# A change to a kernel

A Trainium2 kernel in raw Bass. Each change is traced through the code before it is run; then its result is given, and at the end why.

## The inputs

From the reference program:

~~~python
D_MODEL = 1024
BATCH = 1
SEQ = 128
DEPTH = 4
DEC_BATCH = 1
DEC_SEQ = 256
PAST_LEN = 128
GRID_W = 64
N_MIXERS = 3
N_LAYERS_DA = (DEPTH + 2) // 3
N_LAYERS_RWKV = (DEPTH + 1) // 3
N_LAYERS_SWA = DEPTH // 3
Q_BLOCK = 128
ROPE_BASE = 10000.0
NORM_EPS = 1e-6
D_FF = 4 * D_MODEL
NEG_INF = -1e30
DA_HEAD_DIM = 64
DA_HEADS = D_MODEL // (2 * DA_HEAD_DIM)
RWKV_HEAD = 64
RWKV_HEADS = D_MODEL // RWKV_HEAD
RWKV_DECAY_LORA = 64
RWKV_ICLR_LORA = 64
RWKV_GATE_LORA = 128
RWKV_GN_EPS = 64e-5
SWA_HEAD_DIM = 64
SWA_HEADS = D_MODEL // SWA_HEAD_DIM
SWA_KV_HEADS = SWA_HEADS // 4
SWA_GROUP = SWA_HEADS // SWA_KV_HEADS
WINDOW = 128
kernel_name = 'hybrid_diffusion_prefix_trunk_step'
f32 = jnp.float32
~~~

The reference program's inputs, by name, type and shape:

~~~text
x_prompt: float32 [1, 128, 1024]
x_sample: float32 [1, 256, 1024]
cache_da_k: float32 [1, 2, 128, 8, 128]
cache_da_v: float32 [1, 2, 128, 8, 128]
state_rwkv: float32 [1, 1, 2, 16, 64, 64]
cache_swa_k: float32 [1, 1, 128, 4, 64]
cache_swa_v: float32 [1, 1, 128, 4, 64]
c: float32 [1, 1024]
c_ctx: float32 [1024]
ada_w: float32 [4, 1024, 6144]
ada_b: float32 [4, 6144]
mlp_w1: float32 [4, 1024, 4096]
mlp_w2: float32 [4, 4096, 1024]
da_wqkv: float32 [2, 1024, 3072]
da_q_norm: float32 [2, 64]
da_k_norm: float32 [2, 64]
da_lambda: float32 [2, 4, 64]
da_subln: float32 [2, 128]
da_wo: float32 [2, 1024, 1024]
rwkv_mu: float32 [1, 6, 1024]
rwkv_wrkv: float32 [1, 3, 1024, 1024]
rwkv_w0: float32 [1, 2, 1024]
rwkv_w1: float32 [1, 2, 1024, 64]
rwkv_w2: float32 [1, 2, 64, 1024]
rwkv_a0: float32 [1, 2, 1024]
rwkv_a1: float32 [1, 2, 1024, 64]
rwkv_a2: float32 [1, 2, 64, 1024]
rwkv_g1: float32 [1, 1024, 128]
rwkv_g2: float32 [1, 128, 1024]
rwkv_k_k: float32 [1, 1024]
rwkv_k_a: float32 [1, 1024]
rwkv_r_k: float32 [1, 16, 64]
rwkv_ln_w: float32 [1, 1024]
rwkv_ln_b: float32 [1, 1024]
rwkv_wo: float32 [1, 1024, 1024]
swa_wqkv: float32 [1, 1024, 1536]
swa_q_norm: float32 [1, 64]
swa_k_norm: float32 [1, 64]
swa_sink: float32 [1, 16]
swa_wo: float32 [1, 1024, 1024]
~~~

## The kernel

This version passes the check below. Parts that the changes do not touch are left out, as marked.

~~~python
import math
from contextlib import ExitStack
import numpy as np
import concourse.bass as bass
from concourse import mybir
F32 = mybir.dt.float32
F32R = mybir.dt.float32r
ACT = mybir.ActivationFunctionType
ALU = mybir.AluOpType
AX_X = mybir.AxisListType.X
P = 128
D = 1024
KT = D // P
CTX, LAT, PAST = 128, 256, 128
TOK = CTX + LAT
# ... lines 16 to 21 left out
CH = 64
NCH = TOK // CH
LEVELS = 6
# ... lines 25 to 28 left out
SCALE = HD ** -0.5
GROUPS = ((0, slice(0, CTX)), (1, slice(CTX, TOK)))
SLAB = 256
SLOTS = 4
ADA_SLOTS = 3
ADA_UNITS = 6 * D // SLAB
# ... lines 35 to 41 stand in the diff
CONST_N = _at
def constants():
    c = np.zeros((P, CONST_N), np.float32)
    p = np.arange(P)[:, None]
    q = np.arange(P)[None, :]
    c[:, CONST_COLS["ident"]] = p == q
    c[:, CONST_COLS["blocks"]] = p // 64 == q // 64
    c[:, CONST_COLS["ones"]] = 1
    c[:, CONST_COLS["swap32"]] = p == (q ^ 32)
    c[:, CONST_COLS["swap64"]] = p == (q ^ 64)
    t = np.arange(LAT)
    n_freq = HD // 4
    inv = (np.float32(10000.0) ** (-np.arange(n_freq, dtype=np.float32) / n_freq)).astype(np.float32)
    ang = np.concatenate([(t // GRID_W).astype(np.float32)[:, None] * inv,
                          (t % GRID_W).astype(np.float32)[:, None] * inv], axis=1).astype(np.float32)
    d = np.arange(P) % HD
    c[:, CONST_COLS["cos"]] = np.cos(ang.astype(np.float64))[:, d % 32].T
    c[:, CONST_COLS["sin"]] = (np.sin(ang.astype(np.float64))[:, d % 32] * np.where(d < 32, -1, 1)).T
    band = np.zeros((P, 2, TOK))
    for b in range(2):
        far = np.abs(np.arange(LAT)[None, :] - (np.arange(P)[:, None] + b * P)) > 128
        band[:, b, :LAT][far] = NEG_INF
    c[:, CONST_COLS["band"]] = band.reshape(P, -1)
# ... lines 65 to 81 stand in the diff
    c[:, CONST_COLS["eps"]] = EPS
    c[:, CONST_COLS["gn_eps"]] = GN_EPS
    return c
def over(ap, n):
    return ap.unsqueeze(1).to_broadcast([ap.shape[0], n, ap.shape[1]])
def build(nc, I, O):
    ctx = ExitStack()
    with ctx:
# ... lines 90 to 92 left out
        def sem(name):
            if name not in sems:
                sems[name] = ctx.enter_context(nc.semaphore(name))
            return sems[name]
        const = sb("const", CONST_N)
# ... lines 98 to 104 stand in the diff
        slab = sb("slab", SLOTS, KT, SLAB)
        ada_slab = sb("ada_slab", ADA_SLOTS, KT, SLAB)
        mod = sb("mod", DEPTH, 48, 2)
        ada_b = sb("ada_b", DEPTH * 48)
        cond = sb("cond", KT, 2)
        rstd = sb("rstd", TOK)
# ... lines 111 to 117 stand in the diff
            v = psum[:, b, 0:n]
            return v if len(shape) == 1 else v.rearrange("p (a b) -> p a b", a=shape[0])
        class Carve:
            def __init__(self, of):
                self.at, self.of = 0, of
            def __call__(self, *shape):
                n = int(np.prod(shape))
# ... lines 125 to 138 left out
        class Link:
# ... lines 140 to 142 left out
            def __call__(self, ins):
                self.n += 1
                ins.then_inc(self.sem, 1)
# ... lines 146 to 165 left out
        def load_unit(sp, name, u):
# ... lines 167 to 170 left out
            sp.dma_start(slab[:, g % SLOTS], src(u)).then_inc(slab_ready[g % SLOTS], 16)
# ... lines 172 to 179 left out
        def has_slab(pe, u, it=0):
# ... lines 181 to 194 left out
        def ada_rows(act, layer, it, done, first, rows):
            act.wait_ge(sem(done), first + it * ADA_GROUP)
# ... lines 197 to 208 left out
        def ada_take(dve, layer, it):
# ... lines 210 to 214 left out
            for h in range(2):
                ins = nc.vector.tensor_tensor(dst[:, h], mod_cols(h).rearrange("p (s g) -> p s g", g=2),
                                              b[:, h].unsqueeze(2).to_broadcast([P, ADA_GROUP, 2]), ALU.add)
            ins.then_inc(sem("mod_step"), 1)
# ... lines 219 to 223 left out
        def norm_act(act, layer, half, out, upper=None):
# ... lines 225 to 231 left out
            for k in range(KT):
                act.wait_ge(sem("xn_ready"), b + k + 1)
                for g, t in GROUPS:
                    ins = nc.scalar.activation(out(k, g), hT[:, k, t], ACT.Identity,
                                               scale=mod[:, layer, (3 * half + 1) * KT + k, g:g + 1],
                                               bias=mod[:, layer, 3 * half * KT + k, g:g + 1])
                ins.then_inc(sem("h_ready"), 1)
                if upper is not None and k >= 1:
                    act.wait_ge(sem("h_ready"), b + k)
                    nc.scalar.activation(upper[:, 0, k - 1], hT[:, k - 1], ACT.Copy).then_inc(sem("h_hi"), 1)
            if upper is not None:
                act.wait_ge(sem("h_ready"), b + KT)
                nc.scalar.activation(upper[:, 0, KT - 1], hT[:, KT - 1], ACT.Copy).then_inc(sem("h_hi"), 1)
# ... lines 245 to 262 left out
        def residual(layer, half, n, acc):
            for g, t in GROUPS:
                gate = flat(mod[:, layer, bass.ds(n + (3 * half + 2) * KT, 1), g:g + 1])
                x = flat(xT[:, bass.ds(n, 1), t])
                ins = nc.vector.scalar_tensor_tensor(x, acc[:, t], gate, x, ALU.mult, ALU.add)
# ... lines 268 to 270 left out
        def setup(following, room):
# ... lines 272 to 278 left out
            def row(v):
# ... lines 280 to 406 left out
        def mlp(layer, following):
# ... lines 408 to 414 left out
            with nc.sbuf_tensor(f"parts{layer}", [P, 4 * KT * TOK + 6 * KT * SLAB + KT * CONDW], F32R) as parts, \
# ... lines 416 to 421 left out
                with nc.Block() as block:
                    @block.sync
                    def _(sp):
                        def quarter(i, last):
                            for r in range(UNITS):
                                if not (last and r >= SLOTS):
# ... lines 428 to 432 left out
                                    sp.dma_start(slab[:, slot], mlp_slab(layer, i + q, n)).then_inc(slab_ready[slot], 16)
# ... lines 434 to 479 left out
                    def _(act):
                        def hi(r, i):
# ... lines 482 to 484 left out
                            nc.scalar.activation(w[:, r % 2, 0], slab[:, g % SLOTS], ACT.Copy).then_inc(sem("hi_ready"), 1)
# ... lines 486 to 611 left out
                    nc.tensor.matmul(bank(2 + m % 2, TOK), K["blocks"], ws["sq"][:, m % 2], start=True, stop=True)\
# ... lines 613 to 619 left out
        def qk_act(act, start, n_tiles, ws):
            runs, hb = run_after[start - 1] if start else 0, base("head_sq")
            for n in range(n_tiles + 1):
                if n < n_tiles:
                    act.wait_ge(run_done, runs + n + 1)
                    start_at(act, "head_norm", hb + n - 1)
                    nc.scalar.activation(ws["raw"][:, n % 2], bank(n % 2, TOK), ACT.Copy).then_inc(acc_taken, 1)
# ... lines 627 to 630 left out
                if n >= 1:
# ... lines 632 to 634 left out
                    nc.scalar.activation(ws["rinv"][:, m % 2], bank(2 + m % 2, TOK), ACT.Sqrt, scale=1.0 / HD,
                                         bias=K["eps"]).then_inc(sem("head_std"), 1)
# ... lines 637 to 680 left out
        def turn_keys_act(act, k, kout, n):
            b = base("keys_turned")
            for i in range(2):
                act.wait_ge(sem("keys_turned"), b + i + 1)
                for q in range(0, n, 4):
# ... lines 686 to 689 left out
                    ins = nc.scalar.activation(dst, src, ACT.Copy)
            ins.then_inc(sem("kout_ready"), 1)
# ... lines 692 to 695 left out
        def da(layer, following, room):
# ... lines 697 to 748 left out
            with nc.Block() as block:
# ... lines 750 to 783 left out
                def _(dve):
                    link = Link(dve, "dve_step")
                    for i in range(N + 1):
                        if i < N:
                            n = P * len(keys(units[i][1])[1])
                            dve.wait_ge(sem("scores"), ub + i + 1)
                            for m in range(2):
                                ins = nc.vector.tensor_reduce(neg[:, i % 2, m:m + 1], bank(2 * (i % 2) + m, n), AX_X,
# ... lines 792 to 809 left out
                def _(act):
                    for i in range(N + 2):
# ... lines 812 to 826 left out
                        if i >= 2 and units[i - 2][1] == TT - 1:
                            h = units[i - 2][0]
                            act.wait_ge(sem("pv_done"), ub + i - 1)
                            nc.scalar.activation(o[:, h], bank(6 + h % 2, TOK), ACT.Copy).then_inc(sem("o_ready"), 1)
            add(unit=N, exp_done=2 * N)
            sb_ = base("o_sq")
            with nc.Block() as block:
# ... lines 834 to 845 left out
                def _(act):
                    for h in range(KT):
                        nc.scalar.activation(hT[:, h], o[:, h], ACT.Square).then_inc(sem("o_sq"), 1)
                    for h in range(KT):
                        act.wait_ge(sem("o_sum"), sb_ + h + 1)
                        start_at(act, "o_norm", sb_ + h - 1)
                        nc.scalar.activation(ws["rinv"][:, h % 2], bank(2 + h % 2, TOK), ACT.Sqrt, scale=1.0 / P,
                                             bias=K["eps"]).then_inc(sem("o_std"), 1)
# ... lines 854 to 868 left out
        def swa(layer, following, room):
# ... lines 870 to 886 left out
            with nc.Block() as block:
# ... lines 888 to 907 left out
                def _(act):
# ... lines 909 to 911 left out
                    act.dma_start(sink, I["swa_sink"][0:1].to_broadcast([P, 16])).then_inc(sem("cache_in"), 16)
# ... lines 913 to 934 left out
            with nc.Block() as block:
# ... lines 936 to 975 left out
                def _(dve):
                    link = Link(dve, "dve_step")
                    for i in range(N + 1):
                        if i < N:
# ... lines 980 to 984 left out
                            for m in range(2):
                                s = bank(2 * (i % 2) + m, n)
                                if t == 0:
                                    ins = nc.vector.tensor_scalar(probs[:, i % 2, m, 0:n], s, SCALE, None, ALU.mult)
                                else:
                                    ins = nc.vector.scalar_tensor_tensor(probs[:, i % 2, m], s, SCALE, band[:, t - 1],
# ... lines 991 to 996 left out
                        if i >= 1:
# ... lines 998 to 1003 left out
                            for m in range(2):
                                p = probs[:, u % 2, m, 0:n]
                                ins = nc.vector.tensor_scalar(p, p, inv[:, u % 2, m:m + 1], None, ALU.mult)
                            ins.then_inc(sem("pr_ready"), 1)
                    link.close()
                @block.scalar
                def _(act):
                    for i in range(N + 2):
# ... lines 1012 to 1028 left out
                        if i >= 2 and units[i - 2][1] == TT - 1:
                            h = units[i - 2][0]
                            act.wait_ge(sem("pv_done"), ub + i - 1)
                            nc.scalar.activation(o[:, h], bank(6 + h % 2, TOK), ACT.Copy).then_inc(sem("o_ready"), 1)
# ... lines 1033 to 1050 left out
        def step_loads(sp, j, stage_in):
# ... lines 1052 to 1054 left out
            else:
                sp.wait_ge(sem("proj"), j * 8)
                sp.wait_ge(sem("s0_turned"), j * 2)
            for i, w in enumerate((I["rwkv_w2"][0].rearrange("z r d -> (z r) d"),
                                   I["rwkv_a2"][0].rearrange("z r d -> (z r) d"), I["rwkv_g2"][0])):
                sp.dma_start(slab[:, 3, i, 0:P], w[:, bass.ds(j * P, P)]).then_inc(sem("l_in"), 16)
# ... lines 1061 to 1071 left out
        def rwkv(layer, following, room):
# ... lines 1073 to 1079 left out
            PADS = (0, CTX + 2)
            with nc.Block() as block:
                @block.gpsimd
                def _(pool):
                    for at in (0, CTX + 1, CTX + 2, PAD - 1):
                        ins = nc.gpsimd.memset(hP[:, :, at:at + 1], 0.0)
                    ins.then_inc(sem("pads_zero"), 1)
# ... lines 1087 to 1089 left out
                def _(act):
# ... lines 1091 to 1098 left out
                    for i, f in enumerate((ACT.Tanh, ACT.Copy, ACT.Sigmoid)):
                        ins = nc.scalar.activation(mids[:, i], bank(2 + i, TOK), f)
                    ins.then_inc(sem("tile_done"), 1)
                @block.vector
                def _(dve):
# ... lines 1104 to 1106 left out
                    for k in range(KT):
                        dve.wait_ge(sem("h_ready"), base("sq_ready") + k + 1)
                        d = delta[:, k % 2]
                        for g, t in GROUPS:
                            n = t.stop - t.start
                            ins = nc.vector.tensor_tensor(d[:, t], hP[:, k, PADS[g]:PADS[g] + n],
                                                          hP[:, k, PADS[g] + 2:PADS[g] + 2 + n], ALU.add)
                        link(ins)
                        for g, t in GROUPS:
                            n = t.stop - t.start
                            ins = nc.vector.scalar_tensor_tensor(d[:, t], d[:, t], 0.5, hP[:, k, PADS[g] + 1:PADS[g] + 1 + n],
# ... lines 1118 to 1121 left out
                        for m in (3, 4, 5, 0, 1, 2):
                            dst = xs[:, m, k] if m < 3 else mixed[:, k % 2, m - 3]
                            for g, t in GROUPS:
                                n = t.stop - t.start
                                ins = nc.vector.scalar_tensor_tensor(
                                    dst[:, t], d[:, t], vecs[:, (V_MU + m) * KT + k:(V_MU + m) * KT + k + 1],
                                    hP[:, k, PADS[g] + 1:PADS[g] + 1 + n], ALU.mult, ALU.add)
                            if m == 5:
                                ins.then_inc(sem("mix_ready"), 1)
# ... lines 1131 to 1146 left out
            spare = Carve(ada_slab[:, :, :, :].rearrange("p s k n -> p (s k n)"))
# ... lines 1148 to 1150 left out
            decay, rate, kd = c(2, TOK), c(2, TOK), c(2, TOK)
            cum = c(2, TOK)
            pp, pi = c(2, NCH, CH + 1), c(2, TOK)
# ... lines 1154 to 1160 stand in the diff
            def own(ap):
                return ap.rearrange("p (c t) -> p c t", c=NCH)
# ... lines 1163 to 1169 stand in the diff
            class Step:
                def __init__(self, eng, j):
                    self.eng, self.j, self.made = eng, j, {}
                def wait(self, name, k, back=0):
                    v = self.j * PER[name] + (k + START.get(name, 0) - back * PER[name])
                    self.eng.wait_ge(sem(name), v)
                def inc(self, name, ins):
                    self.made[name] = self.made.get(name, 0) + 1
                    ins.then_inc(sem(name), 1)
                def link(self, name, ins):
                    self.inc(name, ins)
                    self.wait(name, self.made[name])
                def close(self):
                    for n, m in self.made.items():
                        assert m == PER[n], (n, m, PER[n])
            START = {"tile_done": 1}
            PER["dstep"], PER["pstep"] = DSTEPS, PSTEPS
            def chunks(z, s):
                lat = (0, CTX // CH + s if z == 0 else NCH - 1 - s)
                return [lat] + ([(1, s if z == 0 else CTX // CH - 1 - s)] if s < 2 else [])
            def half(z, s):
                cp = s % 2 if z == 0 else 1 - s % 2
                return slice(CH * cp, CH * cp + CH)
            idx = [(hh, tt) for hh in range(2) for tt in range(TT)]
            with nc.Block() as block:
                @block.sync
                def _(sp):
# ... lines 1197 to 1203 stand in the diff
                    for j in range(KT):
                        st = Step(pe, j)
                        st.wait("tile_done", 0)
                        st.wait("l_in", 48)
                        for i, (kind, z, b) in enumerate(((0, 0, 2), (0, 1, 5), (1, 0, 3), (1, 1, 6), (2, 0, 7))):
                            r = slice(0, P) if kind == 2 else slice(64 * z, 64 * z + 64)
                            st.inc("proj", nc.tensor.matmul(bank(b, TOK), slab[r, 3, kind, 0:P], mids[r, kind],
                                                            start=True, stop=True))
                        st.wait("w_in", 48)
                        for m, b in ((1, 1), (0, 0)):
                            for k in range(KT):
                                mm = nc.tensor.matmul(bank(b, TOK), slab[:, m, k, 0:P], xs[:, m, k],
                                                      start=k == 0, stop=k == KT - 1)
                            st.inc("proj", mm)
                        for t in range(TT):
                            for k in range(KT):
                                mm = nc.tensor.matmul(bank(4, TT, P)[:, t], xs[:, 2, k, t * P:(t + 1) * P],
                                                      slab[:, 2, k, 0:P], start=k == 0, stop=k == KT - 1)
                        st.inc("proj", mm)
                        st.wait("state_in", 64)
                        for z in range(2):
                            st.wait("raw", 4)
                            st.inc("s0_turned", nc.tensor.transpose(bank((2, 6)[z], P), stage_in[:, z], K["ident"]))
                        st.wait("kk_sq", 1)
                        st.wait("raw", 5)
                        st.inc("kk_sum", nc.tensor.matmul(bank(1, TOK), K["blocks"], sq, start=True, stop=True))
# ... lines 1230 to 1233 left out
                        for z in range(2):
# ... lines 1235 to 1241 left out
                            for half_, (name, src, b) in enumerate((("prod1", bT, 0), ("prod2", kTil, 2))):
                                if half_:
                                    st.wait("kt_ready", z + 1)
                                for hh in range(2):
                                    r = slice(64 * hh, 64 * hh + 64)
                                    for ch in range(NCH):
                                        q = slice(CH * (ch % 2), CH * (ch % 2) + CH)
                                        at = (ch // 2) * P
                                        mm = nc.tensor.matmul(psum[q, 4 * z + b + hh, at:at + P],
                                                              src[r, z, ch * CH:(ch + 1) * CH],
# ... lines 1252 to 1254 left out
                        for z in range(2):
                            st.wait("lb_ready", z + 1)
                            for hh in range(2):
                                r = slice(64 * hh, 64 * hh + 64)
                                for ch in range(NCH):
                                    q = slice(CH * (ch % 2), CH * (ch % 2) + CH)
                                    at = (ch // 2) * CH
                                    mm = nc.tensor.matmul(psum[q, 4 * z + hh, at:at + CH], AR[r, z, ch, 0],
                                                          bT[r, z, ch * CH:(ch + 1) * CH], start=True, stop=True)
                            st.inc("low", mm)
                        for z in range(2):
                            st.wait("mc_ready", z + 1)
                            for i, src in enumerate((bT, kTil)):
                                for t in range(TT):
                                    mm = nc.tensor.transpose(bank(4 * z + 2 + i, TT, P)[:, t],
                                                             src[:, z, t * P:(t + 1) * P], K["ident"])
                            st.inc("tok_turned", mm)
                        for n in range(1, LEVELS):
                            for z in range(2):
                                m = 2 * (n - 1) + z + 1
                                if n == 1:
                                    st.wait("t_ready", z + 1)
                                    st.wait("tt_ready", z + 1)
# ... lines 1278 to 1303 stand in the diff
                            for z in range(2):
                                q = half(z, s)
                                st.wait("x_ready", 9 + z)
# ... lines 1307 to 1309 left out
                                for stream, ch in chunks(z, s):
                                    at = stream * P
                                    nc.tensor.matmul(psum[q, 4 * z, at:at + P], AR[:, z, ch, 0], S[:, z, stream],
                                                     start=True, stop=False)
                                    for hh in range(2):
                                        mm = nc.tensor.matmul(psum[q, 4 * z, at + 64 * hh:at + 64 * hh + 64],
                                                              MC[q, z, 3 * hh + ch // 2, 0:CH],
# ... lines 1317 to 1319 left out
                            for z in range(2):
                                q = half(z, s)
                                st.wait("r_in", 2 * s + z + 1)
                                st.wait("inv_ready", 9 + z)
                                if s:
                                    st.wait("u_in", 2 * (s - 1) + z + 1)
                                for stream, ch in chunks(z, s):
                                    for hh in range(2):
                                        at = stream * P + 64 * hh
                                        mm = nc.tensor.matmul(psum[q, 4 * z + 1, at:at + 64],
# ... lines 1330 to 1332 left out
                            for z in range(2):
                                q = half(z, s)
                                st.wait("u_in", 2 * s + z + 1)
                                for stream, ch in chunks(z, s):
# ... lines 1337 to 1339 left out
                                    for hh in range(2):
                                        r = slice(64 * hh, 64 * hh + 64)
                                        a2 = stream * P + 64 * hh
                                        nc.tensor.matmul(psum[r, 4 * z + 3, at:at + CH], U[q, z, a2:a2 + 64],
                                                         LB[q, z, 3 * hh + t, CH:2 * CH], start=False, stop=False)
                                        mm = nc.tensor.matmul(psum[r, 4 * z + 3, at:at + CH],
                                                              vtok[q, t, 64 * hh:64 * hh + 64],
                                                              MC[q, z, 3 * hh + t, CH:2 * CH], start=False,
                                                              stop=True)
                                    if s < 3:
                                        a2 = stream * P
                                        nc.tensor.matmul(psum[:, 4 * z + 2, a2:a2 + P], tok[q, z, 0, t],
                                                         U[q, z, a2:a2 + P], start=True, stop=False)
                                        mm = nc.tensor.matmul(psum[:, 4 * z + 2, a2:a2 + P], tok[q, z, 1, t],
# ... lines 1354 to 1356 left out
                        st.inc("mean", nc.tensor.matmul(bank(0, TOK), K["blocks"], yT, start=True, stop=True))
                        st.wait("bonus_in", 1)
                        st.inc("bonus_sum", nc.tensor.matmul(bank(4, TOK), K["blocks"], bonus, start=True, stop=True))
                        st.wait("s_new", 6)
                        for z in range(2):
                            mm = nc.tensor.transpose(bank(2, 2, P)[:, z], S[:, z, 1], K["ident"])
                        st.inc("fin_turned", mm)
                        st.wait("yc_sq", 1)
                        st.inc("var", nc.tensor.matmul(bank(1, TOK), K["blocks"], sq, start=True, stop=True))
                        st.close()
# ... lines 1367 to 1372 stand in the diff
                        st.wait("pj", 1)
                        for i, (dst, v, b) in enumerate(((decay, V_W0, 2), (decay, V_W0, 5), (rate, V_A0, 3), (rate, V_A0, 6))):
                            z = i % 2
                            st.wait("proj", i + 1)
                            st.inc("raw", nc.scalar.activation(dst[:, z], bank(b, TOK), ACT.Sigmoid,
                                                               bias=par[:, v + z:v + z + 1]))
                        st.wait("proj", 6)
                        st.inc("kk_sq", nc.scalar.activation(sq, bank(1, TOK), ACT.Square, scale=par[:, V_KK:V_KK + 1]))
                        st.inc("raw", nc.scalar.activation(kT, bank(1, TOK), ACT.Copy))
                        st.inc("raw", nc.scalar.activation(gT, bank(7, TOK), ACT.Copy))
                        st.wait("proj", 7)
                        st.inc("raw", nc.scalar.activation(rT, bank(0, TOK), ACT.Copy))
                        for z in range(2):
                            st.wait("scan", z + 1)
                            st.inc("powers", nc.scalar.activation(pp[:, z, :, 1 - z:CH + 1 - z], own(cum[:, z]), ACT.Exp,
# ... lines 1388 to 1391 left out
                        st.wait("proj", 8)
                        st.inc("raw", nc.scalar.activation(vtok.rearrange("p t c -> p (t c)"), bank(4, TOK), ACT.Copy))
                        for z in range(2):
                            st.wait("s0_turned", z + 1)
                            st.inc("s0_ready", nc.scalar.activation(S[:, z, 0], bank((2, 6)[z], P), ACT.Copy))
                        st.wait("v_turned", 1)
                        st.inc("raw", nc.scalar.activation(vT, bank(0, TOK), ACT.Copy))
                        for z in range(2):
                            st.wait("tok_turned", z + 1)
                            st.inc("tok_ready", nc.scalar.activation(
                                tok[:, z].rearrange("p a t c -> p a (t c)"), psum[:, 4 * z + 2:4 * z + 4, 0:TOK], ACT.Copy))
                        for n in range(1, LEVELS):
                            for z in range(2):
                                m = 2 * (n - 1) + z + 1
                                st.wait("x_done", m)
                                if n > 1:
# ... lines 1408 to 1413 stand in the diff
                                n = P * len(chunks(z, s))
                                st.wait("r_done", 2 * s + z + 1)
                                if s:
                                    st.wait("u_done", 2 * (s - 1) + z + 1)
                                st.inc("r_in", nc.scalar.activation(R[q, z, 0:n], psum[q, 4 * z, 0:n], ACT.Copy))
                            for z in range(2):
# ... lines 1420 to 1424 left out
                                st.inc("u_in", nc.scalar.activation(U[q, z, 0:n], psum[q, 4 * z + 1, 0:n], ACT.Copy))
                        st.wait("s_done", 8)
                        st.inc("y_sum", nc.scalar.activation(yT, bank(3, TOK), ACT.Copy))
# ... lines 1428 to 1430 left out
                        st.inc("fin_ready", nc.scalar.activation(stage_out.rearrange("p z c -> p (z c)"), bank(2, 2 * P),
                                                                 ACT.Copy))
                        st.wait("var", 1)
                        st.inc("gn_std", nc.scalar.activation(inv, bank(1, TOK), ACT.Sqrt, scale=1.0 / HD,
                                                              bias=K["gn_eps"]))
                        st.close()
                        act.wait_ge(sem("fin_ready"), j + 1)
                        for z in range(2):
                            for hh in range(2):
                                r = slice(64 * hh, 64 * hh + 64)
                                act.dma_start(flat3(O["new_state_rwkv"][0, 0, z, bass.ds(j * 2 + hh, 1)]),
                                              stage_out[r, z, r]).then_inc(sem("state_out"), 16)
                        act.wait_ge(sem("state_out"), j * 64 + 64)
# ... lines 1444 to 1449 stand in the diff
                        st.wait("tile_done", 0)
                        st.link("pstep", nc.gpsimd.tensor_copy(par[:, 0:15], vec3[:, :, bass.ds(j, 1)].rearrange("p v k -> p (v k)")))
                        st.inc("pj", nc.gpsimd.tensor_scalar(par[:, V_1KA:V_1KA + 1], par[:, V_KA:V_KA + 1], -1.0, 1.0,
# ... lines 1453 to 1458 left out
                        st.wait("raw", 7)
                        for z in range(2):
                            st.wait("powers", 2 * z + 1)
# ... lines 1462 to 1480 stand in the diff
                        st.close()
                @block.vector
                def _(dve):
                    for j in range(KT):
                        st = Step(dve, j)
                        def link(ins):
                            st.link("dstep", ins)
                        st.wait("pj", 1)
                        for z in range(2):
                            st.wait("raw", z + 1)
                            rev = slice(None) if z == 0 else slice(None, None, -1)
                            st.inc("scan", nc.vector.tensor_tensor_scan(cum[:, z, rev], K["restart"], decay[:, z, rev], 0.0,
# ... lines 1493 to 1503 left out
                        for z in range(2):
# ... lines 1505 to 1507 left out
                            before = pp[:, z, :, 0:CH] if z == 0 else pp[:, z, :, 1:CH + 1]
# ... lines 1509 to 1512 left out
                        for z in range(2):
                            for name, dst, b, prod in (("lb_ready", LB, 0, "prod1"), ("mc_ready", MC, 2, "prod2")):
                                st.wait(prod, z + 1)
                                src = psum[:, 4 * z + b:4 * z + b + 2, 0:TOK].rearrange("p h (t c) -> p h t c", t=TT)
                                m = causal[:, z].unsqueeze(1).unsqueeze(1).to_broadcast([P, 2, TT, 2 * CH])
                                st.inc(name, nc.vector.tensor_tensor(
                                    dst[:, z].rearrange("p (h t) c -> p h t c", h=2), src, m, ALU.mult))
                        for z in range(2):
                            st.wait("low", z + 1)
                            src = psum[:, 4 * z:4 * z + 2, 0:TT * CH].rearrange("p h (t c) -> p h t c", t=TT)
                            m = first[:, z].unsqueeze(1).unsqueeze(1).to_broadcast([P, 2, TT, CH])
# ... lines 1524 to 1541 stand in the diff
                                cs = chunks(z, s)
                                end = CH if z == 0 else 0
                                for stream, ch in cs:
                                    pc = pp[:, z, ch, end:end + 1]
                                    ins = nc.vector.scalar_tensor_tensor(fresh[:, z, stream], psum[:, 4 * z + 2, stream * P:(stream + 1) * P],
                                                                         pc, K["blocks"], ALU.mult, ALU.mult)
                                link(ins)
                                for stream, ch in cs:
                                    pc = pp[:, z, ch, end:end + 1]
                                    ins = nc.vector.scalar_tensor_tensor(S[:, z, stream], S[:, z, stream], pc, fresh[:, z, stream],
                                                                         ALU.mult, ALU.add)
                                st.inc("s_new", ins)
# ... lines 1554 to 1640 left out
    I = {n[3:]: nc.dram_tensor(n, a.shape, mybir.dt.from_np(a.dtype), kind="ExternalInput").ap()
         for n, a in arrays.items()}
# ... lines 1643 to 1646 left out
~~~

## The check

Each version is built for the chip and then run in the instruction-level simulator with its race detector on. The run must end, and the outputs must be finite and agree with the reference within bounds. A version can fail by a data race, a semaphore race, a deadlock, NaN or inf, wrong values, a read of memory that it has not written, or a refusal by the build. The simulator fills memory that was never written with NaN and refuses most reads of bytes that still belong to an earlier tile. The race detector takes semaphore waits and drains, with what follows from them, as order. Queue order serves between TensorE's matmuls and transposes, except in the row-tile case below; on another engine it does not order a compute instruction's write after an earlier compute instruction's read, whatever the distance. It also counts as data races, when nothing orders them, two engines on one PSUM bank and 32-partition quadrant, reads included; two matmuls from different row tiles of one tiling mode into one bank and quadrant; and two Pool instructions in which different Q7 cores both read or both write the same 16 partitions, the cores being counted from each operand's start partition. A wait on an engine's compute instruction covers its earlier compute instructions. Most reads of SBUF or PSUM bytes last written under another tensor's name are refused, padding included.

## Change 1, to the kernel above

~~~diff
--- before.py
+++ after.py
@@ -35,7 +35,7 @@
 CONST_COLS = {}
 _at = 0
 for _name, _n in (("ident", P), ("blocks", P), ("ones", P), ("swap32", P), ("swap64", P), ("cos", LAT), ("sin", LAT),
-                  ("band", 2 * TOK), ("eye64", 64), ("first", 2 * 64), ("levels", 2 * LEVELS * 64),
+                  ("band", 2 * TOK), ("eye64", 64), ("first", 2 * 64), ("pairs", 2 * 64), ("levels", 2 * (LEVELS - 1) * 128),
                   ("causal", 2 * 128), ("add_parts", 12), ("restart", TOK), ("eps", 1), ("gn_eps", 1)):
     CONST_COLS[_name] = slice(_at, _at + _n)
     _at += _n
@@ -65,17 +65,20 @@
     r = np.arange(P)[:, None] % 64
     s = np.arange(64)[None, :]
     c[:, CONST_COLS["eye64"]] = r == s
-    first, levels, causal = np.zeros((P, 2, 64)), np.zeros((P, 2, LEVELS, 64)), np.zeros((P, 2, 2, 64))
+    first, causal, levels = np.zeros((P, 2, 64)), np.zeros((P, 2, 2, 64)), np.zeros((P, 2, LEVELS, 2, 64))
     for z in range(2):
         row, col = (r, s) if z == 0 else (63 - r, 63 - s)
         first[:, z] = (row // 2 == col // 2) & (row > col)
         for n in range(LEVELS):
             w = 1 << n
-            levels[:, z, n] = (row // (2 * w) == col // (2 * w)) & (row // w < col // w)
+            mask = (row // (2 * w) == col // (2 * w)) & (row // w < col // w)
+            levels[:64, z, n, 0] = mask[:64]
+            levels[64:, z, n, 1] = mask[64:]
         causal[:, z, 0] = row < col
         causal[:, z, 1] = row <= col
     c[:, CONST_COLS["first"]] = first.reshape(P, -1)
-    c[:, CONST_COLS["levels"]] = levels.reshape(P, -1)
+    c[:, CONST_COLS["pairs"]] = (levels[:, :, 0, 0] + levels[:, :, 0, 1]).reshape(P, -1)
+    c[:, CONST_COLS["levels"]] = levels[:, :, 1:].reshape(P, -1)
     c[:, CONST_COLS["causal"]] = causal.reshape(P, -1)
     c[:, CONST_COLS["add_parts"]] = (p < 24) & (p // 4 == q[:, :12] // 2) & (p % 2 == q[:, :12] % 2)
     c[:, CONST_COLS["restart"]] = (np.arange(TOK) % CH != 0)[None, :]
@@ -98,7 +101,8 @@
         K = {n: const[:, s] for n, s in CONST_COLS.items()}
         band = K["band"].rearrange("p (b t) -> p b t", b=2)
         first = K["first"].rearrange("p (z t) -> p z t", z=2)
-        levels = K["levels"].rearrange("p (z n t) -> p z n t", z=2, n=LEVELS)
+        pairs = K["pairs"].rearrange("p (z t) -> p z t", z=2)
+        levels = K["levels"].rearrange("p (z n t) -> p z n t", z=2, n=LEVELS - 1)
         causal = K["causal"].rearrange("p (z t) -> p z t", z=2)
         xT = sb("xT", KT, TOK)
         hT = sb("hT", KT, TOK)
@@ -111,7 +115,7 @@
         small = sb("small", 8)
         vecs = sb("vecs", 120)
         lam = sb("lam", 8)
-        ROOM = 27900
+        ROOM = 27260
         psum = ctx.enter_context(nc.psum_tensor("psum", [P, 8, 512], F32))
         def bank(b, *shape):
             n = int(np.prod(shape))
@@ -1154,7 +1158,9 @@
             AR, bT, kTil = c(2, NCH, 2, CH), c(2, TOK), c(2, TOK)
             LB, MC = spare(2, 6, 2 * CH), spare(2, 6, 2 * CH)
             T, TTr, X = c(2, 6, CH), c(2, 6, CH), c(2, 6, CH)
-            LM = spare(2, 2, 6, CH)
+            LM = spare(2, 6, P)
+            TTr2 = [slab[:, z, 0:6, P:2 * P] for z in range(2)]
+            X2 = [slab[:, 2 + z, 0:6, P:2 * P] for z in range(2)]
             tok = spare(2, 2, TT, P)
             R, U = c(2, 2 * P), c(2, 2 * P)
             fresh = c(2, 2, P)
@@ -1163,7 +1169,7 @@
             PER = dict(raw=9, tile_done=1, proj=8, pj=1, kk_sum=1, kk_sq=1, kk_std=1, kk_max=1, v_turned=1, s0_turned=2,
                        s0_ready=2, scan=2, powers=4, ar_ready=2, r_ready=2, bt_ready=2, kt_ready=2, kd_ready=2,
                        prod1=2, prod2=2, low=2, lb_ready=2, mc_ready=2, t_ready=2, tt_ready=2, lm_ready=10,
-                       x_done=10, x_ready=10, inv_done=10, inv_ready=10, tok_turned=2, tok_ready=2,
+                       x_done=10, x_ready=10, x2_ready=10, inv_done=10, inv_ready=10, ttr2_ready=8, tok_turned=2, tok_ready=2,
                        r_done=8, r_in=8, u_done=8, u_in=8, s_done=8, s_new=6, y_in=1, y_sum=1, mean=1, yc=1, yc_sq=1,
                        var=1, gn_std=1, bonus_in=1, bonus_sum=1, fin_turned=1, fin_ready=1, zero=1, bb=2,
                        state_in=64, state_out=64, w_in=48, l_in=48, dstep=0, pstep=0)
@@ -1197,7 +1203,7 @@
                     sp.wait_ge(sem("proj"), PER["proj"])
                     for j in range(1, KT):
                         step_loads(sp, j, stage_in)
-                    sp.wait_ge(sem("proj"), KT * PER["proj"])
+                    sp.wait_ge(sem("inv_done"), KT * PER["inv_done"])
                     load_first(sp, f"wo{layer}")
                 @block.tensor
                 def _(pe):
@@ -1278,26 +1284,26 @@
                                 else:
                                     st.wait("inv_ready", m - 2)
                                     st.wait("x_ready", m - 2)
+                                    st.wait("x2_ready", m - 2)
                                 st.wait("lm_ready", m)
                                 for i in range(6):
-                                    for cp in range(2):
-                                        q = slice(CH * cp, CH * cp + CH)
-                                        mm = nc.tensor.matmul(psum[q, 4 * z, i * CH:(i + 1) * CH], LM[q, z, n % 2, i],
-                                                              T[q, z, i], start=True, stop=True)
+                                    mm = nc.tensor.matmul(psum[:, 4 * z, i * CH:(i + 1) * CH], LM[:, z, i],
+                                                          T[:, z, i], start=True, stop=True)
                                 st.inc("x_done", mm)
                             for z in range(2):
                                 m = 2 * (n - 1) + z + 1
                                 st.wait("x_ready", m)
                                 if n == 1:
                                     st.wait("tok_ready", z + 1)
+                                if n < LEVELS - 1:
+                                    st.wait("ttr2_ready", m)
+                                    for i in range(6):
+                                        nc.tensor.matmul(psum[:, 4 * z + 2, i * CH:(i + 1) * CH], TTr2[z][:, i],
+                                                         X[:, z, i], start=True, stop=True)
+                                st.wait("x2_ready", m)
                                 for i in range(6):
-                                    for cp in range(2):
-                                        q = slice(CH * cp, CH * cp + CH)
-                                        if n < LEVELS - 1:
-                                            nc.tensor.matmul(psum[q, 4 * z + 2, i * CH:(i + 1) * CH], TTr[q, z, i],
-                                                             X[q, z, i], start=True, stop=True)
-                                        mm = nc.tensor.matmul(psum[q, 4 * z + 1, i * CH:(i + 1) * CH], X[q, z, i],
-                                                              TTr[q, z, i], start=True, stop=True)
+                                    mm = nc.tensor.matmul(psum[:, 4 * z + 1, i * CH:(i + 1) * CH], X2[z][:, i],
+                                                          TTr[:, z, i], start=True, stop=True)
                                 st.inc("inv_done", mm)
                         new = [0, 0]
                         for s in range(4):
@@ -1367,6 +1373,7 @@
                 @block.scalar
                 def _(act):
                     act.wait_ge(sem("ends_one"), 1)
+                    act.wait_ge(sem("blocks_zero"), 4)
                     for j in range(KT):
                         st = Step(act, j)
                         st.wait("tile_done", 0)
@@ -1408,6 +1415,10 @@
                                     st.wait("inv_done", m - 2)
                                 st.inc("x_ready", nc.scalar.activation(X[:, z].rearrange("p i t -> p (i t)"),
                                                                        bank(4 * z, TOK), ACT.Copy))
+                                for q in (slice(0, CH), slice(CH, P)):
+                                    ins = nc.scalar.activation(X2[z][q, :, q], psum[q, 4 * z, 0:TOK].rearrange(
+                                        "p (i t) -> p i t", i=6), ACT.Copy)
+                                st.inc("x2_ready", ins)
                         for s in range(4):
                             for z in range(2):
                                 q = half(z, s)
@@ -1444,6 +1455,8 @@
                 @block.gpsimd
                 def _(pool):
                     nc.gpsimd.memset(pp, 1.0).then_inc(sem("ends_one"), 1)
+                    for blocks in (*TTr2, *X2):
+                        nc.gpsimd.memset(blocks, 0.0).then_inc(sem("blocks_zero"), 1)
                     vec3 = vecs[:, :].rearrange("p (v k) -> p v k", k=KT)
                     for j in range(KT):
                         st = Step(pool, j)
@@ -1462,19 +1475,22 @@
                             st.inc("r_ready", nc.gpsimd.tensor_tensor(AR[:, z, :, 1], own(rT), pp[:, z, :, 1 - z:CH + 1 - z],
                                                                       ALU.mult))
                         eye = over(K["eye64"], 6)
+                        def level(n, z):
+                            st.inc("lm_ready", nc.gpsimd.tensor_tensor(
+                                LM[:, z].rearrange("p i (h t) -> p i h t", h=2),
+                                LB[:, z, :, 0:CH].unsqueeze(2).to_broadcast([P, 6, 2, CH]),
+                                levels[:, z, n - 1].rearrange("p (h t) -> p h t", h=2).unsqueeze(1)
+                                .to_broadcast([P, 6, 2, CH]), ALU.mult))
                         for z in range(2):
                             st.wait("lb_ready", z + 1)
-                            st.link("pstep", nc.gpsimd.tensor_tensor(TTr[:, z], LB[:, z, :, 0:CH], over(levels[:, z, 0], 6),
+                            st.link("pstep", nc.gpsimd.tensor_tensor(TTr[:, z], LB[:, z, :, 0:CH], over(pairs[:, z], 6),
                                                                      ALU.mult))
                             st.inc("tt_ready", nc.gpsimd.tensor_tensor(TTr[:, z], TTr[:, z], eye, ALU.add))
-                            st.inc("lm_ready", nc.gpsimd.tensor_tensor(LM[:, z, 1], LB[:, z, :, 0:CH],
-                                                                       over(levels[:, z, 1], 6), ALU.mult))
+                            level(1, z)
                         for n in range(2, LEVELS):
                             for z in range(2):
-                                if n >= 3:
-                                    st.wait("x_done", 2 * (n - 3) + z + 1)
-                                st.inc("lm_ready", nc.gpsimd.tensor_tensor(LM[:, z, n % 2], LB[:, z, :, 0:CH],
-                                                                           over(levels[:, z, n], 6), ALU.mult))
+                                st.wait("x_done", 2 * (n - 2) + z + 1)
+                                level(n, z)
                         st.link("pstep", nc.gpsimd.tensor_tensor(bonus, kd[:, 0], kd[:, 1], ALU.add))
                         st.link("pstep", nc.gpsimd.tensor_tensor(bonus, bonus, rT, ALU.mult))
                         st.inc("bonus_in", nc.gpsimd.tensor_scalar(bonus, bonus, par[:, V_RK:V_RK + 1], None, ALU.mult))
@@ -1524,18 +1540,26 @@
                             link(nc.vector.tensor_tensor(T[:, z].rearrange("p (h t) c -> p h t c", h=2), src, m, ALU.mult))
                             st.inc("t_ready", nc.vector.tensor_tensor(T[:, z], T[:, z], over(K["eye64"], 6), ALU.add))
                         st.wait("t_ready", 2)
+                        def blocks_of_t(z):
+                            for q in (slice(0, CH), slice(CH, P)):
+                                ins = nc.vector.tensor_copy(TTr2[z][q, :, q], TTr[q, z])
+                            st.inc("ttr2_ready", ins)
+                        for z in range(2):
+                            st.wait("tt_ready", z + 1)
+                            blocks_of_t(z)
                         for n in range(1, LEVELS):
                             for z in range(2):
                                 st.wait("inv_done", 2 * (n - 1) + z + 1)
-                                if n == 1:
-                                    st.wait("tt_ready", z + 1)
-                                else:
+                                if n > 1:
                                     st.wait("inv_ready", 2 * (n - 2) + z + 1)
                                 if n < LEVELS - 1:
                                     t = T[:, z].rearrange("p i t -> p (i t)")
                                     nc.vector.tensor_tensor(t, bank(4 * z + 2, TOK), t, ALU.add)
                                 t = TTr[:, z].rearrange("p i t -> p (i t)")
                                 st.inc("inv_ready", nc.vector.tensor_tensor(t, bank(4 * z + 1, TOK), t, ALU.add))
+                                if n < LEVELS - 2:
+                                    st.wait("inv_ready", 2 * (n - 1) + z + 1)
+                                    blocks_of_t(z)
                         for s in range(3):
                             for z in range(2):
                                 st.wait("s_done", 2 * s + z + 1)
~~~

### Trace

1. Hunks in order.
- `CONST_COLS`: "levels" goes from 2*6*64 = 768 to 2*5*128 = 1280 columns, and "pairs" adds 128.
- `constants()`: `levels` becomes [P,2,6,2,64], split by partition half.
- Views: `pairs` is added, and `levels` is viewed with n=5.
- `ROOM`: 27900 to 27260.
- Buffers: `LM` becomes spare(2,6,P). `TTr2` and `X2` alias slab slots 0-1 and 2-3, k 0:6, columns 128:256.
- `PER`: x2_ready=10, ttr2_ready=8.
- sync: `load_first` waits on inv_done.
- PE: 64-row matmul pairs become full 128-row matmuls on banks 4z, 4z+1, 4z+2.
- ACT: waits blocks_zero 4 and writes X2.
- Pool: four memsets, `level(n, z)`, and a tighter x_done wait.
- DVE: `blocks_of_t` copies TTr into TTr2.

2. Space. Constants grow by 128 + 1280 - 768 = 640 words. Old shared words: const 3534, xT and hT 6144, slab 8192, ada_slab 6144, mod 384, ada_b 192, cond 16, rstd 384, small/vecs/lam 136, which is 25126. With ROOM 27900 that makes 53026 words = 212104 bytes. The Trainium skill's SBUF page gives about 208 KiB usable, or about 212,800, leaving about 700 bytes. The new total is 25766 + 27260 = 53026, unchanged. The spare carve holds LB 1536, MC 1536, LM 1536 and tok 1536, which is 6144 = 3*8*256, exactly full as before. Whether the rwkv carve needs more than 27260, and whether the `mlp` tensors fit beside 640 more words, depends on lines left out.

3. Mask shapes. `levels[:64, z, n, 0]` and `levels[64:, z, n, 1]` make block-diagonal masks. "pairs" is [P,2,64], the sum of both halves at n=0, hence the old level 0. `levels[:, :, 1:]` is 2*5*128 = 1280 columns, and `level` indexes n-1 for n = 1..5, so 0..4. Its three operands are [P,6,2,64], three free dimensions, all in SBUF and starting at partition 0. That suits Pool, and all Pool operands count cores from the same start.

4. Matmul algebra. LM[:, z, i] is 128 by 128 with zeros off the two 64-blocks, so `LM.T @ T` gives the two old half products on partitions 0-63 and 64-127. The same holds for `TTr2.T @ X` and `X2.T @ TTr`. Outputs are 6*64 = 384 fp32 columns, inside one bank, each with start=True. The array has a single row tile at K=128, so no pair of row tiles shares the bank among these matmuls.

5. Who writes the off-diagonal zeros? Pool memsets all four [P,6,128] views once. ACT has `act.wait_ge(sem("blocks_zero"), 4)`, and only four increments exist; `N_LAYERS_RWKV` is (4+1)//3 = 1, so one pass. DVE has no blocks_zero wait. Is its copy unordered against the memset? Its `st.wait("tt_ready", z + 1)` waits on a later Pool instruction, which covers the memsets. PE reaches TTr2 through ttr2_ready and X2 through x2_ready.

6. Do loads overwrite the zeros? The printed `step_loads` line writes `slab[:, 3, i, 0:P]`, and every PE weight read uses 0:P, so columns 128:256 are apart. The remaining load lines are omitted. `load_first` writes whole slots, and its wait is now inv_done 8*10 = 80, the last X2 read. The last TTr2 read is earlier on PE, and so are the proj reads of 0:P.

7. LM, single buffer. Level 1 increments lm_ready to 1, 2. For n=2, z=0 Pool waits x_done 1, the level-1 reader; n=5, z=1 waits 2*3+2 = 8, level 4. PE waits lm_ready m = 2(n-1)+z+1, up to 10. Can this cycle? x_done 1 needs lm_ready 1, not 3, so it cannot. In the next step `lb_ready` follows PE products issued after the previous x_done.

8. ACT and bank 4z. x_ready is incremented before the two X2 reads of bank 4z. Could PE overwrite the bank after x_ready alone? At level n+1 PE also has `st.wait("x2_ready", m - 2)`. After level 5 the recurrence writes bank 4z with `st.wait("x_ready", 9 + z)`; PE has already passed `st.wait("x2_ready", m)` with m = 9, 10 before its inverse matmuls. X2 itself is rewritten only after inv_done m-2. In the next step, x_done comes after the old inverse matmuls on PE.

9. TTr2 counts. Initial copies give ttr2_ready 1, 2; n = 1, 2, 3 (`n < LEVELS - 2`) give 3..8. PE waits m for n = 1..4, so 1..8. For n=2, z=0 it waits 3, the copy made after level 1. `st.wait("inv_ready", 2 * (n - 1) + z + 1)` precedes each such copy, so DVE does not read its own unfinished TTr. TTr2 is overwritten after inv_done of the same level, whose PE reads precede it.

10. TTr write after read on DVE. The copy reads TTr, and the next level's add writes it; the check does not accept DVE queue order here. The add waits inv_done 2n+z+1, and PE reached that only after ttr2_ready for that level, which the copy increments. At level 5 no new copy exists, and the level-4 chain covers the last one. The first copy of each pair is covered by the second's increment.

11. Banks 4z+1 and 4z+2. PE passes inv_ready m-2 before each new level, which DVE raises after reading both banks (bank 4z+2 earlier in its queue). At n=1, `tok_ready` and `t_ready` release their former readers. Moving the tt_ready waits ahead of the DVE level loop keeps Pool's TTr write ordered: Pool's path to tt_ready needs only lb_ready and earlier signals, all raised before this point on DVE.

12. Counts asserted in `close`: x2_ready 5*2 = 10, ttr2_ready 2+6 = 8, lm_ready 2+8 = 10; the pstep and dstep links are unchanged in number. The ACT outputs and DVE copies go to SBUF at start partitions 0 and 64, matching their sources.

13. No fault is established. The riskiest new access is the second ACT read of bank 4z after x_ready; PE's x2_ready wait closes it. The risk left is in omitted lines, the carve against 27260 and the `mlp` space above all. The forecast is a pass.

Verdict before the run: it passes the check (chance of passing: 82 in 100).

### Result

The version passed the check.

## Why change 1 passed

A near version failed with a data race:

~~~text
RaceCondition: Serialization hazard (Pool instruction with Q7 core 4 reading SBUF partitions 64-79 then Pool instruction with Q7 core 0 reading SBUF partitions 64-79): the earlier instruction is Pool instruction #70 and engine Pool is only synchronized with Pool instructions through #69 when the current instruction issues; two Q7 cores both reading, or both writing, the same 16 SBUF partitions at the same time can corrupt data and hang the Pool engine (seen on trn2 hardware). Make the Pool engine wait for the earlier instruction's completion before it issues the current one.
Earlier instruction:
[cut]
~~~

From that version to this one (the hunks that bear on the fault; 5 others are left out):

~~~diff
--- before.py
+++ after.py
@@ -72,9 +72,12 @@
         for n in range(LEVELS):
             w = 1 << n
-            levels[:, z, n] = (row // (2 * w) == col // (2 * w)) & (row // w < col // w)
+            mask = (row // (2 * w) == col // (2 * w)) & (row // w < col // w)
+            levels[:64, z, n, 0] = mask[:64]
+            levels[64:, z, n, 1] = mask[64:]
         causal[:, z, 0] = row < col
         causal[:, z, 1] = row <= col
     c[:, CONST_COLS["first"]] = first.reshape(P, -1)
-    c[:, CONST_COLS["levels"]] = levels.reshape(P, -1)
+    c[:, CONST_COLS["pairs"]] = (levels[:, :, 0, 0] + levels[:, :, 0, 1]).reshape(P, -1)
+    c[:, CONST_COLS["levels"]] = levels[:, :, 1:].reshape(P, -1)
     c[:, CONST_COLS["causal"]] = causal.reshape(P, -1)
     c[:, CONST_COLS["add_parts"]] = (p < 24) & (p // 4 == q[:, :12] // 2) & (p % 2 == q[:, :12] % 2)
@@ -99,5 +102,6 @@
         band = K["band"].rearrange("p (b t) -> p b t", b=2)
         first = K["first"].rearrange("p (z t) -> p z t", z=2)
-        levels = K["levels"].rearrange("p (z n t) -> p z n t", z=2, n=LEVELS)
+        pairs = K["pairs"].rearrange("p (z t) -> p z t", z=2)
+        levels = K["levels"].rearrange("p (z n t) -> p z n t", z=2, n=LEVELS - 1)
         causal = K["causal"].rearrange("p (z t) -> p z t", z=2)
         xT = sb("xT", KT, TOK)
@@ -1454,6 +1458,4 @@
                     for blocks in (*TTr2, *X2):
                         nc.gpsimd.memset(blocks, 0.0).then_inc(sem("blocks_zero"), 1)
-                    nc.gpsimd.memset(LM, 0.0).then_inc(sem("lm_zero"), 1)
-                    pool.wait_ge(sem("lm_zero"), 1)
                     vec3 = vecs[:, :].rearrange("p (v k) -> p v k", k=KT)
                     for j in range(KT):
@@ -1475,11 +1477,12 @@
                         eye = over(K["eye64"], 6)
                         def level(n, z):
-                            for q in (slice(0, CH), slice(CH, P)):
-                                ins = nc.gpsimd.tensor_tensor(LM[q, z, :, q], LB[q, z, :, 0:CH],
-                                                              over(levels[q, z, n], 6), ALU.mult)
-                            st.inc("lm_ready", ins)
+                            st.inc("lm_ready", nc.gpsimd.tensor_tensor(
+                                LM[:, z].rearrange("p i (h t) -> p i h t", h=2),
+                                LB[:, z, :, 0:CH].unsqueeze(2).to_broadcast([P, 6, 2, CH]),
+                                levels[:, z, n - 1].rearrange("p (h t) -> p h t", h=2).unsqueeze(1)
+                                .to_broadcast([P, 6, 2, CH]), ALU.mult))
                         for z in range(2):
                             st.wait("lb_ready", z + 1)
-                            st.link("pstep", nc.gpsimd.tensor_tensor(TTr[:, z], LB[:, z, :, 0:CH], over(levels[:, z, 0], 6),
+                            st.link("pstep", nc.gpsimd.tensor_tensor(TTr[:, z], LB[:, z, :, 0:CH], over(pairs[:, z], 6),
                                                                      ALU.mult))
                             st.inc("tt_ready", nc.gpsimd.tensor_tensor(TTr[:, z], TTr[:, z], eye, ALU.add))
~~~

The change needs `LM` block-diagonal, and Pool could most easily have broken there. Two half-partition products would do it, and the near version issued them: `LM[q, z, :, q]` for `q` at 0 and at 64. Its run stopped with Q7 core 4 and then core 0 both reading partitions 64-79, the earlier instruction being Pool #70 and the synchronisation reaching only #69.

The pair is not named. Likely #70 is the `tt_ready` add on `TTr[:, z]`, since the `pstep` link waits only for the multiply before it. The later one is likely the `q = slice(CH, P)` product. Counted from each operand's start, partitions 64-79 belong to core 4 for a start of 0 and to core 0 for a start of 64.

The passing version issues one product over all 128 partitions. `LM[:, z]`, `LB[:, z, :, 0:CH]` and `levels[:, z, n - 1]` all start at 0, so each partition keeps its core. The split moved into the mask: `levels[:64, z, n, 0]` and `levels[64:, z, n, 1]`. The product writes the off-diagonal zeros too, so `memset(LM, 0.0)` went.

The deciding rule, with cores counted from the operand's start, comes from the check and the message. The half copies remain only on ACT and DVE.

On a chip. No chip run of this version is shown, and a pass in the simulator leaves that open.

The trace in hindsight. The forecast was right. Step 3 decided it: all three operands of `level` lie in SBUF and start at partition 0, so cores are counted alike. Step 13 ranked ACT's second read of bank `4z` as riskiest; the near run stopped at Pool instead, while `x2_ready` does close that ACT read.

The sums recount: 53026 words, 212104 bytes, about 700 spare; `ttr2_ready` 2 + 6 = 8, `lm_ready` 10, `inv_done` 80.

Steps 2 and 6 rested on left-out lines: the carve against 27260, the `mlp` space and the other `step_loads` writes. The pass settles those doubts for the build and the simulator.

To carry over. When a Pool operation is split by partition half, count the Q7 cores from each operand's start and look for a wait against the neighbouring full-range Pool instructions. Masking over all 128 partitions from start 0 keeps the map of cores unchanged.
